# A change to a kernel

A Trainium2 kernel in raw Bass. Each change is traced through the code before it is run; then its result is given, and at the end why.

## The inputs

From the reference program:

~~~python
D_MODEL = 1024
BATCH = 1
SEQ = 512
DEPTH = 1
HEAD_DIM = 64
RWKV_HEADS = 16
RWKV_DIM = RWKV_HEADS * HEAD_DIM
DECAY_LORA = 64
AAA_LORA = 64
GATE_LORA = 160
GN_EPS = HEAD_DIM * 1e-5
RWKV_IN = 3 * RWKV_DIM + DECAY_LORA + AAA_LORA + GATE_LORA
DIL_GROUPS = ((128, 1), (512, 4), (2048, 16))
HEADS_PER_GROUP = 4
ATTN_HEADS = 3 * HEADS_PER_GROUP
ATTN_DIM = ATTN_HEADS * HEAD_DIM
ATTN_OUT_DIM = HEADS_PER_GROUP * HEAD_DIM
IN_SPLITS = (RWKV_DIM, RWKV_DIM, RWKV_DIM, DECAY_LORA, AAA_LORA, GATE_LORA,
             ATTN_DIM, ATTN_DIM, ATTN_DIM, D_MODEL, D_MODEL)
N_IN = RWKV_IN + 3 * ATTN_DIM + 2 * D_MODEL
MEM_LEN = 256
XATTN_HEADS = 4
XATTN_HEAD_DIM = D_MODEL // XATTN_HEADS
FFN_DIM = 4 * D_MODEL
NORM_EPS = 1e-6
DEPTH_2 = 2
F_WIDTH = D_MODEL
F_GROUP_DIM = 128
F_GROUPS = F_WIDTH // F_GROUP_DIM
RET_HEADS = 4
RET_DK = D_MODEL // RET_HEADS
RET_DV = D_MODEL // RET_HEADS
RET_QK = RET_HEADS * RET_DK
RET_V = RET_HEADS * RET_DV
CHUNK = 128
N_MOD = 6
def setup_inputs(seed=0):
    out = dict(first_inputs(seed))
    for name, value in second_inputs(seed + 1).items():
        if name != "x":
            out[name + "_2"] = value
    return out
def setup_inputs(seed=0):
    import zlib
    import numpy as np
    out = dict(_drawn_inputs(seed))
    spreads = {}
    factors = {'norm_mix_g': 3.945,
     'w2': 3.452,
     'a0': 4.133,
     'k_k': 5.35,
     'k_a': 3.173,
     'gn_w': 8.0,
     'gn_b': 8.0,
     'norm_x_g': 8.0,
     'norm_mem_g': 8.0,
     'norm_ffn_g': 3.089,
     'norm1_g_2': 7.319,
     'norm2_g_2': 6.045,
     'conv_b_2': 6.457,
     'final_g_2': 2.843}
    for name, (base, spread) in spreads.items():
        noise = np.random.default_rng([zlib.crc32(name.encode()), seed]).standard_normal(out[name].shape)
        drawn = base * np.exp(spread * noise) if base else spread * noise
        out[name] = __import__('jax').numpy.asarray(drawn.astype(out[name].dtype))
    for name, factor in factors.items():
        out[name] = (out[name] * factor).astype(out[name].dtype)
    return out
~~~

## The kernel

This version passes the check below. Parts that the changes do not touch are left out, as marked.

~~~python
import itertools
from contextlib import ExitStack
import numpy as np
import concourse.bass as bass
from concourse import mybir
P = 128
F32 = mybir.dt.float32
F32R = mybir.dt.float32r
ALU = mybir.AluOpType
ACT = mybir.ActivationFunctionType
AX_X = mybir.AxisListType.X
D = 1024
S = 512
M = 256
KT = D // P
# ... lines 16 to 23 left out
LAYERS = 2
RING, RAWS = 5, 3
# ... lines 26 to 29 left out
UNIT = 1024
# ... lines 31 to 33 left out
ADA_BLOCKS = LAYERS * ADA // (KT * ADA_GROUPS)
# ... lines 35 to 45 left out
for _l in range(LAYERS):
# ... lines 47 to 136 left out
        on, uses, nxt = {}, [0] * BANKS, 0
# ... lines 138 to 144 left out
    def split(self, name, buf, n, free_after, but=0):
# ... lines 146 to 153 left out
def make_plan():
# ... lines 155 to 186 left out
    before = "x_out"
# ... lines 188 to 191 left out
        before = f"down{c}"
    for l in range(LAYERS):
# ... lines 194 to 206 left out
        before = f"ret_out{l}"
# ... lines 208 to 214 left out
def build_program(nc, plan, ap, out):
# ... lines 216 to 225 left out
            UNIT_FREE[u] = ("tile_done", t + 1)
# ... lines 227 to 230 left out
    with ctx:
# ... lines 232 to 238 left out
        w_raw = sb("w_raw", [P, RAWS, UNIT])
        w_hi = sb("w_hi", [P, RING, UNIT], F32R)
        w_lo = sb("w_lo", [P, RING, UNIT], F32R)
# ... lines 242 to 383 left out
        COS = reset
        SIN = take(S)
        RET_AT = free_at[0]
        RQ = take(2, S)
        RKY = take(2, S)
        RV = take(TC, 256)
        RP = take(TC, S)
        RQ_LO, RK_LO = (arena_r[:, RET_AT + 2 * S * i:RET_AT + 2 * S * (i + 1)].rearrange("p (a s) -> p a s", s=S)
                        for i in range(2))
        RV_LO = arena_r[:, RET_AT + 4 * S:RET_AT + 6 * S].rearrange("p (a b) -> p a b", b=256)
        RP_LO = arena_r[:, RET_AT + 6 * S:RET_AT + 10 * S].rearrange("p (a s) -> p a s", s=S)
        ROT = take(4, S)
        STRIP = take(896)
        RG = take(2, S)
        RY = take(2, S)
        ret_shift = take(2 * TC)
        RV_NEXT = arena[:, 2 * KT * S:2 * KT * S + TC * 256].rearrange("p (a b) -> p a b", b=256)
        RQ_HI, RK_HI = acts["YA"][:, 0], acts["YA"][:, 1]
        RV_HI = squares_r[:, :, :]
        RP_HI = acts["A2"][:, :, KT - 2:KT, :]
        free_at[0] = base
        FRAW = take(2, 528)
        CONV = take(2, 2, S)
        y_scratch = nc.dram_tensor("y_scratch", (PAIRS - 1, P, S), F32).ap()
        mods = small[:, 0:2 * ADA]
        scaled = small[:, 2 * ADA:2 * ADA + 32]
        c_act = small[:, 4 * ADA:4 * ADA + ADA_CHUNKS]
        half_bias = small[:, 2 * ADA + 40:2 * ADA + 56]
        w_ends = small[:, 2 * ADA + 56:2 * ADA + 72].rearrange("p (a c) -> p a c", a=2)
        norm_sums = small[:, 2 * ADA + 32:2 * ADA + 40]
        value_sums = small[:, 2 * ADA + 80:2 * ADA + 88]
        both_gains = small[:, 2 * ADA + 72:2 * ADA + 80]
        spare = small[:, 4 * ADA - 1:4 * ADA]
        half_k_a, rest_k_a = small[:, 0:KT], small[:, KT:2 * KT]
        def shifts_of(l, i):
            return mods[:, ADA * l + 24 * i:ADA * l + 24 * i + KT]
        ADA_SPAN, ADA_LATE = 2 * FF1 - KT, 2
        def ada_units(i):
            return range(2 * ADA * i // ADA_SPAN, 2 * ADA * (i + 1) // ADA_SPAN)
        block = ctx.enter_context(nc.Block())
        def bank_of(t):
            return tiles[t]["bank"]
        def evacuated(eng, t):
            eng.wait_ge(sem(f"bank_free{bank_of(t)}"), tiles[t]["use"])
        def all_evacuated(eng, stage):
            for t in tiles[stages[stage][1] - 1]["on"].values():
                evacuated(eng, t)
        def unit_free(eng, u):
            signal, value = UNIT_FREE[u]
            eng.wait_ge(sem(signal), value)
        NOW = list(range(stages["qk1"][0], stages["v1"][1])), list(range(stages["lora"][0], stages["rkv0"][1]))
        SLOTS = [(8, 8, 0), (8, 8, 0), (8, 8, 8), (8, 8, 8), (4, 4, 0), (8, 4, 0), (4, 8, 0), (8, 8, 0)]
        def att_width(it):
            return ((it % TC + 1) * 2 + min(it % TC + 1, 2)) * P
        def turned_banks(it):
            return [(b, 512 * i, min(512, 2 * att_width(it) - 512 * i)) for i, b in enumerate((4, 5, 6, 0, 1))
                    if 512 * i < 2 * att_width(it)]
        def slot_pieces(it, part):
            n = sum(sum(x) for x in SLOTS[:it]) + sum(SLOTS[it][:part])
            return range(n, n + SLOTS[it][part])
        def slot_tiles(it, part):
            ts = NOW[0] + NOW[1]
            return [ts[n // KT] for n in slot_pieces(it, part) if n % KT == KT - 1]
        def units_until(end):
            at = {}
            for j, t in enumerate(NOW[0] + NOW[1]):
                for i, (u, _, _) in enumerate(tiles[t]["blocks"]):
                    at[u] = KT * j + i
            return max([min(at)] + [u + RING for u in at if at[u] <= end])
        assert sum(map(sum, SLOTS)) == KT * (len(NOW[0]) + len(NOW[1])) and sum(map(sum, SLOTS[:TC])) == KT * len(NOW[0])
        def tile_done(eng, t):
            eng.wait_ge(sem("tile_done"), t + 1)
        VALUE_UNITS = [b[0] for b in tiles[stages["mem_v"][0]]["blocks"][::2]] + [
            b[0] for b in tiles[stages["mem_v"][0] + 2]["blocks"][::2]]
        FOURIER_TILES = [t for l in range(LAYERS) for t in plan.gates[f"fourier_out{l}"][1]]
        SUM_UNITS, DIFFERENCE_UNITS = [], {}
        for l in range(LAYERS):
            for p in range(KT // 2):
                u, v = (tiles[plan.folded[l][what, p]]["blocks"][0][0] for what in ("even", "odd"))
                DIFFERENCE_UNITS[v] = len(SUM_UNITS)
# ... lines 464 to 469 stand in the diff
        def middle_columns(x):
            return x.rearrange("p (k f) -> p k f", f=P)[:, :, 0:KT]
        def low_made(eng, u):
            if u in BY_VECTOR:
                eng.wait_ge(sem("w_low_vector"), BY_VECTOR.index(u) + 1)
            else:
                eng.wait_ge(sem("w_low"), u + 1 - sum(1 for v in BY_VECTOR if v <= u))
        def weights_of(u):
            if u in SUM_UNITS:
                return W_SUMS[:, SUM_UNITS.index(u) % 2, :]
            if u in DIFFERENCE_UNITS:
                return W_DIFFERENCES[DIFFERENCE_UNITS[u] % 2]
            return w_raw[:, u % RAWS, :]
        STEPS = [("aB", "v"), ("bM", "v"), ("X0", "a"), ("P1", "v"), ("kM", "v"), ("D1", "v"), ("tV", "a"),
                 ("P2", "v"), ("X1", "a"), ("zz", "a"), ("D2", "v"), ("X2", "a"), ("P3", "v"), ("D3", "v"),
                 ("tK", "a"), ("P4", "v"), ("X3", "a"), ("D4", "v"), ("Z", "a"), ("X4", "a"), ("P5", "v"),
                 ("tA", "a"), ("D5", "v"), ("tB", "a"), ("X5", "a"), ("TAX", "a"), ("N", "v"), ("RM", "v"),
                 ("scan", "v"), ("Y", "a")]
        STEP_AT, EMPTIED = [], {}
        for p in range(PAIRS):
            for name, e in STEPS:
                if name != "zz" or p + 1 < PAIRS:
                    EMPTIED[name, p] = e, 1 + sum(1 for key in STEP_AT if EMPTIED[key][0] == e)
                    STEP_AT.append((name, p))
        STEP_NO = {key: n for n, key in enumerate(STEP_AT)}
        def emptied(eng, name, p):
            e, n = EMPTIED[name, p]
            eng.wait_ge(sem("rw_emptied_" + e), n)
        def made(eng, name, p):
            early = 1 if name == "aB" and p else 0
            late = 1 if name == "Y" and p + 1 < PAIRS else 0
            eng.wait_ge(sem("rw_made"), STEP_NO[name, p] + 1 - early + late)
        def slot_of(name, p):
            return psum[:, 3:5, :] if STEP_NO[name, p] % 2 else psum[:, 5:7, :]
        def in_columns(name, p, w):
            return slot_of(name, p)[:, :, 0:4 * w].rearrange("p b (d s) -> p b d s", s=w)
        def by_token(x):
            return x.rearrange("p d h s -> p h d s")
        def by_head(x):
            return x.rearrange("p (d r) s -> p r d s", r=2)
        HALVES = slice(0, CH), slice(CH, P)
        def state(c):
            return SC_[:, c, :] if c > 1 else NP_[:, 0, :]
        def by_chunk(a):
            return a.rearrange("p (c t) -> p c t", t=CH)
        SIDE = [(n, 0) for n in ("zw", "za", "kb")]
        for p in range(PAIRS + 1):
            for n, q in (("bo", p), ("ty", p - 1), ("ks", p + 1), ("zg", p - 1), ("kb", p + 1)):
                if 0 <= q < PAIRS:
                    SIDE.append((n, q))
        SIDE_AT = {}
        for n, key in enumerate(SIDE):
            SIDE_AT[key] = n
        def side_free(eng, name, p):
            if SIDE_AT[name, p]:
                eng.wait_ge(sem("side_emptied"), SIDE_AT[name, p])
        def side_made(eng, name, p):
            eng.wait_ge(sem("side_made"), sum(1 for n, _ in SIDE[:SIDE_AT[name, p] + 1] if n != "kb"))
        def rsqrt(n):
            return stats[:, n % 2, :]
        def beside(p):
            if p + 2 < PAIRS:
                return list(range(*stages[f"rkv{p + 2}"]))
            t = stages["gate_a"][0] + 4 * (p + 2 - PAIRS)
            return list(range(t, t + 4))
        NORMS = ["mix", "mem", "x", "ffn", "final", "n2_0", "n1_1", "n2_1", "out"]
        CLOSED = {"final": f"down{len(chunks_of(FF1)) - 1}"}
        for l in range(LAYERS):
            CLOSED[f"n2_{l}"] = f"out{l}"
            CLOSED["out" if l == LAYERS - 1 else f"n1_{l + 1}"] = f"ff_out{l}_{len(chunks_of(FF2)) - 1}"
        FULL = KT - TAIL
        def squares_before(name):
            return sum(FULL + 2 * TAIL if n in CLOSED else KT for n in NORMS[:NORMS.index(name)])
        def half_square(name, j, h):
            return squares_before(name) + FULL + TAIL * h + j - FULL
        def half_tile(name, j):
            return TAIL * list(CLOSED).index(name) + j - FULL
        LATE_AT, STAT_AT, CAST_AT = (1, 3, 5), 7, (0, 2, KT - 1)
        def half_cols(h):
            return slice(W2 * h, W2 * (h + 1))
# ... lines 550 to 557 left out
        def raw_free(eng, u):
            if u in SUM_UNITS:
                eng.wait_ge(sem("w_summed"), SUM_UNITS.index(u) + 1)
            elif u in DIFFERENCE_UNITS:
                eng.wait_ge(sem("w_summed"), DIFFERENCE_UNITS[u] + 1)
            else:
                low_made(eng, u)
        def normalised_half(q):
            for l in range(LAYERS):
# ... lines 567 to 588 left out
        for l in range(LAYERS):
# ... lines 590 to 600 left out
        def _(sp):
            first_up = min(u for u, _, _ in tiles[stages["up0"][0]]["blocks"])
            for u in range(n_units):
# ... lines 604 to 615 left out
                k = u % RAWS
                if u >= RAWS:
                    raw_free(sp, u - RAWS)
                if u == 0:
                    sp.dma_start(params[:, 0:KT], ap["params"][:, 0:KT]).then_inc(sem("ld_gain"), 16)
                sp.dma_start(w_raw[:, k, :], ap["weights"][u]).then_inc(sem(f"w_landed{k}"), 16)
# ... lines 622 to 634 left out
        def _(pool):
            done = [0]
            def low_weights(end):
                for u in range(done[0], min(end, n_units)):
                    if u in BY_VECTOR:
                        continue
                    k = u % RING
                    pool.wait_ge(sem("w_high" if u else "first_high"), u + 1)
                    if u >= RING:
                        unit_free(pool, u - RING)
                    if u in MIDDLE_UNITS:
                        nc.gpsimd.tensor_tensor(middle_columns(w_lo[:, k, :]), middle_columns(w_raw[:, u % RAWS, :]),
                                                middle_columns(w_hi[:, k, :].bitcast(F32)), ALU.subtract).then_inc(sem("w_low"), 1)
                        continue
                    for c in range(0, UNIT, UNIT // 4):
                        if u == 0 and c == UNIT // 2:
                            pool.wait_ge(sem("w_high"), 1)
                        cols = slice(c, c + UNIT // 4)
                        ins = nc.gpsimd.tensor_tensor(w_lo[:, k, cols], weights_of(u)[:, cols], w_hi[:, k, cols].bitcast(F32),
                                                      ALU.subtract)
                        if u < 2 and c < UNIT - UNIT // 4:
                            ins.then_inc(sem("first_low"), 1)
                    ins.then_inc(sem("w_low"), 1)
                done[0] = max(done[0], min(end, n_units))
            nc.gpsimd.memset(exponent[:], -0.5).then_inc(sem("exponent_set"), 1)
            pool.wait_ge(sem("exponent_set"), 1)
            low_weights(4)
            pool.wait_ge(sem("sq_used"), KT - 1)
            for r, (t, cols, *ahead) in enumerate(REQUESTS):
                ahead = ahead[0] if ahead else AHEAD
                low_weights(max(u for u, _, _ in tiles[t]["blocks"]) + 1 + ahead if t is not None else AHEAD)
# ... lines 666 to 670 left out
            low_weights(n_units)
# ... lines 672 to 676 left out
        def _(pe):
            seen = {"low": 0, "weights": 0, "folded": 0, "spectrum": 0}
            def tile(t, first_conv, n=S, only=None, half=None, norm=None, scaled=True, inside=None):
# ... lines 680 to 688 left out
                for i, (u, col, k) in enumerate(T["blocks"]):
# ... lines 690 to 704 left out
                    if T["rows"]:
                        w = T["width"]
                        xs = [src[:, q, k, T["token"] * P:(T["token"] + 1) * P] for q in range(2)]
                        wh, wl = w_hi[:, s, col:col + w], w_lo[:, s, col:col + w]
# ... lines 709 to 712 left out
                    else:
                        wh, wl = w_hi[:, s, col:col + P], w_lo[:, s, col:col + P]
# ... lines 715 to 724 left out
                    mm.then_inc(sem("tile_done"), 1)
                elif last and norm:
                    mm.then_inc(sem("half_done"), 1)
            def folded_tile(l, what):
# ... lines 729 to 732 left out
                for i, (u, col, k) in enumerate(T["blocks"]):
# ... lines 734 to 740 left out
                    wh, wl = w_hi[:, s, col:col + m], w_lo[:, s, col:col + m]
# ... lines 742 to 745 left out
                mm.then_inc(sem("tile_done"), 1)
            def fourier_tile(i):
# ... lines 748 to 752 left out
                for n, (u, col, k) in enumerate(T["blocks"]):
# ... lines 754 to 762 left out
                    wh, wl = w_hi[:, s, col:col + P], w_lo[:, s, col:col + P]
# ... lines 764 to 770 left out
                    sem("tile_done"), 1)
# ... lines 772 to 1371 left out
            for l in range(LAYERS):
# ... lines 1373 to 1492 left out
                for c, _ in enumerate(chunks_of(FF2)):
# ... lines 1494 to 1499 left out
                    else:
                        closing(f"ff_out{l}_{c}", f"ff{l}_{c}", "out" if l == LAYERS - 1 else f"n1_{l + 1}", 2)
# ... lines 1502 to 1508 left out
        def _(act):
# ... lines 1510 to 1523 left out
            def cast_to(last):
                while ahead[0] <= last:
                    u, k = ahead[0], ahead[0] % RING
                    if u in SUM_UNITS:
                        act.wait_ge(sem("w_summed"), SUM_UNITS.index(u) + 1)
                    elif u in DIFFERENCE_UNITS:
                        act.wait_ge(sem("w_summed"), DIFFERENCE_UNITS[u] + 1)
                    else:
                        act.wait_ge(sem(f"w_landed{u % RAWS}"), 16 * (u // RAWS + 1))
                    if u >= RING:
                        unit_free(act, u - RING)
                    x, y = w_hi[:, k, :], weights_of(u)
# ... lines 1536 to 1624 left out
            for j in range(KT):
# ... lines 1626 to 1629 left out
                if j == 1:
                    act.wait_ge(sem("w_landed0"), 16)
                    nc.scalar.copy(w_hi[:, 0, UNIT // 2:UNIT], w_raw[:, 0, UNIT // 2:UNIT]).then_inc(sem("w_high"), 1)
# ... lines 1633 to 1948 left out
            for l in range(LAYERS):
# ... lines 1950 to 1979 left out
                def high_spectrum(p):
                    act.wait_ge(sem("f_made"), KT // 2 * l + p + 1)
                    if p == 2:
                        low_made(act, SUM_UNITS[(KT + KT // 2) * l + 3] + 1)
# ... lines 1984 to 1996 left out
                cast_to(SUM_UNITS[(KT + KT // 2) * l])
                folded_high(6)
                cast_to(SUM_UNITS[(KT + KT // 2) * l] + 1)
# ... lines 2000 to 2023 left out
                cast_to(SUM_UNITS[(KT + KT // 2) * l + KT // 2 + 2])
# ... lines 2025 to 2031 left out
                for j in range(KT):
# ... lines 2033 to 2035 left out
                    if j < 4:
                        cast_to(SUM_UNITS[(KT + KT // 2) * l + KT // 2 + 4 + j])
# ... lines 2038 to 2102 left out
                            rotated_high(hd + 1, 1, RK_HI, RKY)
                            take_values(hd + 1)
                        else:
                            take_next_values(hd + 1)
                            rotated_high(hd + 1, 1, RK_HI, RKY)
                    for d in range(2):
                        high(splits[f"ret{l}"][0] + 2 * hd + d)
                gates(plan.gates[f"ret_out{l}"][0])
                for j in range(KT):
                    if j >= KT - 2:
                        cast_opening(f"out{l}", j - (KT - 3))
                    high(splits[f"m{l}"][0] + j, src=MERGED[:, j, :])
                closing(f"n2_{l}", f"ff_in{l}_0")
                high_halves(f"n2_{l}", f"n2_{l}", f"ff_in{l}_0", shifts_of(l, 1))
                for c, (a, n) in enumerate(chunks_of(FF2)):
                    t0 = stages[f"ff_in{l}_{c}"][0]
                    q = splits[f"ff{l}_{c}"][0]
                    for j in range(n):
                        i = FF2 * l + a + j
                        for half in range(2):
                            if 2 * i + half >= 2:
                                act.wait_ge(sem("conv_done"), 2 * i + half - 1)
                            take_tile(t0 + 2 * j + half, FRAW[:, half, 8:8 + S])
                        act.wait_ge(sem("conv_done"), 2 * i + 1)
                        done(nc.scalar.activation(CONV[:, i % 2, 0, :], CONV[:, i % 2, 0, :], ACT.Gelu), "gelu")
                        if j:
                            high(q + j - 1)
                    high(q + n - 1)
                    t0 = stages[f"ff_out{l}_{c}"][0]
                    if c < len(chunks_of(FF2)) - 1:
                        for t in range(t0, t0 + 8):
                            follow(t)
                    elif l < LAYERS - 1:
                        closing(f"n1_{l + 1}", f"fourier_in{l + 1}")
                    else:
                        closing("out")
                        for j in range(FULL + 1, KT):
                            square_half("out", j, 1)
                        follow(len(tiles) - 1)
            for j in range(POOL_FROM, KT):
                x = H[:, j, half_cols(1)]
                done(nc.scalar.activation(x, x, ACT.Identity, scale=prm("g_out", j)), "y_gained")
            act.wait_ge(sem("spread_again"), 1)
            act.wait_ge(sem("y_gained"), KT - POOL_FROM)
            nc.scalar.copy(LAST_INVERSE, banks[6][:, half_cols(0)]).then_inc(sem("inverse_copied"), 1)
            for j0, j1 in ((POOL_FROM, KT - 1), (KT - 1, KT)):
                act.wait_ge(sem("y_done_pool"), j1 - POOL_FROM)
                act.dma_start(out[:, j0:j1, half_cols(1)], H[:, j0:j1, half_cols(1)]).then_inc(sem("stored_last"), 16)
        @block.vector
        def _(dve):
            counts = {}
            V_ = nc.vector
            def do(ins, signal="vector_step", value=None):
                if value is None:
                    value = counts[signal] = counts.get(signal, 0) + 1
                ins.then_inc(sem(signal), 1)
                dve.wait_ge(sem(signal), value)
            def take_tile(t, make_op):
                tile_done(dve, t)
                do(make_op(banks[bank_of(t)]), f"bank_free{bank_of(t)}", tiles[t]["use"])
            def take_low(t, dst, high, n=S, scale=None):
                counts["xa_high"] = counts.get("xa_high", 0) + 1
                dve.wait_ge(sem("xa_high"), counts["xa_high"])
                if scale is None:
                    take_tile(t, lambda b: V_.tensor_tensor(dst, b[:, 0:n], high.bitcast(F32), ALU.subtract))
                else:
                    take_tile(t, lambda b: V_.scalar_tensor_tensor(dst, b[:, 0:n], scale, high.bitcast(F32), ALU.mult,
                                                                   ALU.subtract))
            def low(q, shift=None, src=None):
                buf, j, _, cols = conv[q]
                if splits["n_mem"][0] <= q < splits["n_mem"][1]:
                    cols = slice(0, M)
                dve.wait_ge(sem("high_done"), q + 1)
                o, h = acts[buf][:, 1, j, cols], acts[buf][:, 0, j, cols].bitcast(F32)
                x = split_source(q, cols) if src is None else src
                if shift is None:
                    do(V_.tensor_tensor(o, x, h, ALU.subtract), "low_done")
                else:
                    do(V_.scalar_tensor_tensor(o, x, shift, h, ALU.add, ALU.subtract), "low_done")
            def low_weights(u):
# ... lines 2183 to 2189 stand in the diff
                    make_op(q - q0, tmp[:, q % 2, :])
                    if q - q0 in weights:
                        low_weights(weights[q - q0])
                    beside(q - q0)
                    if q > q0:
                        low(q - 1, None if shifts is None else shifts[:, q - 1 - q0:q - q0])
                low(q1 - 1, None if shifts is None else shifts[:, q1 - 1 - q0:q1 - q0])
            def statistic(src, count, cols, eps):
                r = counts.get("stats_ready", 0)
                if r >= 2:
                    dve.wait_ge(sem("spread"), r - 1)
                if eps is None:
                    do(V_.tensor_scalar(rsqrt(r)[:, 0:cols], src, count, None, ALU.max), "stats_ready")
                else:
                    do(V_.tensor_scalar(rsqrt(r)[:, 0:cols], src, 1.0 / count, eps, ALU.mult, ALU.add), "stats_ready")
            def spread_out():
                dve.wait_ge(sem("spread"), counts["stats_ready"])
            def add_squares(name, j, n=S):
                s = squares_before(name) + j
                if 0 <= j < KT - 1:
                    dve.wait_ge(sem("sq_ready"), s + 1)
                    o, x = square_sum[:, 0:n], squares[:, s % 2, 0:n]
                    do(V_.tensor_copy(o, x) if j == 0 else V_.tensor_tensor(o, o, x, ALU.add), "sq_used", s + 1)
            def add_half_squares(name, j, h):
                s = half_square(name, j, h)
                dve.wait_ge(sem("sq_ready"), s + 1)
                o = square_sum[:, half_cols(h)]
                do(V_.tensor_tensor(o, o, squares[:, s % 2, half_cols(h)], ALU.add), "sq_used", s + 1)
                if name == "final":
                    add_scaled(s - squares_before(name), half_cols(h))
            def add_scaled(s, cols):
                dve.wait_ge(sem("scaled_sq_ready"), s + 1)
                o, x = scaled_square_sum[:, cols], scaled_squares[:, s % 2, cols]
                do(V_.tensor_tensor(o, o, x, ALU.add) if s else V_.tensor_copy(o, x), "scaled_sq_used", s + 1)
            def final_statistic(h):
                if h:
                    dve.wait_ge(sem("scaled_sq_used"), FULL + TAIL * (h + 1))
                r, c0 = counts["stats_ready"], TC // 2 * h
                dve.wait_ge(sem("spread"), r - 1)
                one, two = rsqrt(r)[:, 0:TC // 2], rsqrt(r)[:, TC // 2:TC]
                do(V_.tensor_scalar(one, half_bank(h)[:, c0:c0 + TC // 2], 1.0 / D, EPS, ALU.mult, ALU.add))
                do(V_.reciprocal(two, one))
                do(V_.scalar_tensor_tensor(two, half_bank(h)[:, TC + c0:TC + c0 + TC // 2], 1.0 / D, two, ALU.mult, ALU.mult))
                do(V_.tensor_scalar(two, two, EPS, None, ALU.add), "stats_ready")
            def half_statistic(name, h):
                if h:
                    dve.wait_ge(sem("sq_used"), half_square(name, KT - 1, h) + 1)
                else:
                    dve.wait_ge(sem("first_half_summed"), list(CLOSED).index(name) + 1)
                if name == "final":
                    final_statistic(h)
                    return
                statistic(half_bank(h)[:, TC // 2 * h:TC // 2 * (h + 1)], D, TC // 2, EPS)
            def spread_of(name):
                if name == "final":
                    r = counts["stats_ready"] - 1
                    dve.wait_ge(sem("inverse_ready"), r + 1)
                    one, two = rsqrt(r)[:, 0:TC // 2], rsqrt(r)[:, TC // 2:TC]
                    do(V_.tensor_tensor(two, two, one, ALU.mult), "both_inverses")
                spread_out()
            def add_half(name, j, h, scale):
                t = stages[CLOSED[name]][0] + j
                x, y = H[:, j, half_cols(h)], banks[bank_of(t)][:, half_cols(h)]
                if h:
                    tile_done(dve, t)
                else:
                    dve.wait_ge(sem("half_done"), half_tile(name, j) + 1)
                ins = (V_.tensor_tensor(x, x, y, ALU.add) if scale is None else
                       V_.scalar_tensor_tensor(x, y, scale, x, ALU.mult, ALU.add))
                do(ins, *((f"bank_free{bank_of(t)}", tiles[t]["use"]) if h else ("half_taken", half_tile(name, j) + 1)))
            def closing(name, scale, behind=lambda j: None):
                t0 = stages[CLOSED[name]][0]
                for j in range(FULL + 1):
                    if j:
                        add_squares(name, j - 1)
                        if name == "final":
                            add_scaled(j - 1, slice(0, S))
                    if j < FULL:
                        add_to_h(t0 + j, j, scale(j))
                    else:
# ... lines 2270 to 2320 left out
            dve.wait_ge(sem("w_landed0"), 16)
            do(V_.tensor_copy(w_hi[:, 0, 0:UNIT // 2], w_raw[:, 0, 0:UNIT // 2]), "first_high")
            dve.wait_ge(sem("ld_gain"), 16)
            for j in range(KT):
                dve.wait_ge(sem("x_high"), j + 1)
                do(V_.scalar_tensor_tensor(acts["A2"][:, 1, j, :], H[:, j, :], prm("g_mix", j),
                                           acts["A2"][:, 0, j, :].bitcast(F32), ALU.mult, ALU.subtract), "x_low")
# ... lines 2328 to 2351 left out
            def difference(t, i):
                evacuated(dve, t)
                raw = RAW[:, i % 2, :]
                do(V_.tensor_tensor(DIFF, raw[:, 7:7 + S], raw[:, 8:8 + S], ALU.subtract))
# ... lines 2356 to 2423 left out
            def sums_before(p):
                do(V_.tensor_tensor(WX, CS, SW, ALU.subtract), "rw_cs")
# ... lines 2426 to 2464 left out
            def low_products(p):
                dve.wait_ge(sem("rk_high"), p + 1)
                do(V_.tensor_tensor(RKL, RK, RKH.bitcast(F32), ALU.subtract), "rk_low")
            def low_gate_inputs():
                dve.wait_ge(sem("gate_inputs_high"), 1)
                do(V_.tensor_tensor(GD_LO, GD[:, 0, :], GD_HI[:, 0, :].bitcast(F32), ALU.subtract))
                rows = slice(32, 64)
                do(V_.tensor_tensor(GD_HI[rows, 1, :], GD[rows, 1, :], GD_HI[rows, 1, :].bitcast(F32), ALU.subtract))
            def low_gate_weights(p):
                dve.wait_ge(sem("lw_g_high"), p + 1)
                do(V_.tensor_tensor(LW_G_LO, LW_G[:, 0, :], LW_G_HI[:, 0, :].bitcast(F32), ALU.subtract))
                rows = slice(64, 96)
                do(V_.tensor_tensor(LW_G_HI[rows, 1, :], LW_G[rows, 1, :], LW_G_HI[rows, 1, :].bitcast(F32), ALU.subtract),
# ... lines 2478 to 2719 left out
            split_all("n_x", lambda j, d: scaled_by(d, H[:, j, :], prm("g_x", j), "tmp_ready"),
                      weights={1: BY_VECTOR[0], 5: BY_VECTOR[1], 7: BY_VECTOR[2]}, beside=beside_norm)
# ... lines 2722 to 2725 left out
            for hd in range(XH):
# ... lines 2727 to 2737 left out
                for m in range(2):
                    dve.wait_ge(sem("x_turned"), 2 * hd + m + 1)
                    do(V_.tensor_tensor(XPT_LO[:, m, :], banks[6 + m][:], XPT_HI[:, m, :].bitcast(F32), ALU.subtract),
# ... lines 2741 to 2750 left out
            def weighted_low(j):
                dve.wait_ge(sem("high_done"), splits["n_ffn"][0] + j + 1)
                do(V_.scalar_tensor_tensor(acts["A1"][:, 1, j, :], H[:, j, :], prm("g_ffn", j),
                                           acts["A1"][:, 0, j, :].bitcast(F32), ALU.mult, ALU.subtract), "low_done")
# ... lines 2755 to 2781 left out
            for c, _ in enumerate(chunks_of(FF1)):
# ... lines 2783 to 2789 left out
                def behind(j):
                    modulate(16 * c + 8 + j)
                    l = 16 * c + 8 + j - (ADA_SPAN + ADA_LATE + 2)
                    if 0 <= l < LAYERS:
# ... lines 2794 to 2800 left out
                    if l == LAYERS:
# ... lines 2802 to 2806 left out
                        add_to_h(stages[f"down{c}"][0] + j, j)
                        behind(j)
            for l in range(LAYERS):
                def mod(which, j):
                    return mods[:, ADA * l + 8 * which + j:ADA * l + 8 * which + j + 1]
                def gain(i):
                    return lambda j: scaled[:, 16 * l + 8 * i + j:16 * l + 8 * i + j + 1]
                do(V_.tensor_scalar(TWICE, shifts_of(l, 0), 2.0, None, ALU.mult))
                for x in (FIRST_HALF, SECOND_HALF):
                    do(V_.tensor_scalar(x[:, :, W2], shifts_of(l, 0), -1.0, None, ALU.mult))
                def fold(j):
                    x, y, o = FIRST_HALF[:, j, :], SECOND_HALF[:, j, ::-1], tmp[:, j % 2, :]
                    do(V_.scalar_tensor_tensor(o[:, 0:HALF_WAVES], x, TWICE[:, j:j + 1], y, ALU.add, ALU.add))
                    do(V_.tensor_tensor(o[:, HALF_WAVES:S], x[:, 1:W2], y[:, 1:W2], ALU.subtract), "nf_ready")
                def folded_low(j):
                    dve.wait_ge(sem("nf_high"), KT * l + j + 1)
                    do(V_.tensor_tensor(acts["A2"][:, 1, j, :], tmp[:, j % 2, :], acts["A2"][:, 0, j, :].bitcast(F32),
                                        ALU.subtract), "nf_low")
                def sums_free(i):
                    if i >= 2:
                        low_made(dve, SUM_UNITS[i - 2])
                def input_sums(p):
                    i = (KT + KT // 2) * l + p
                    u = SUM_UNITS[i]
                    for v in (u, u + 1):
                        dve.wait_ge(sem(f"w_landed{v % RAWS}"), 16 * (v // RAWS + 1))
                    sums_free(i)
                    x, y = w_raw[:, u % RAWS, :], w_raw[:, (u + 1) % RAWS, :]
                    do(V_.tensor_tensor(W_SUMS[:, i % 2, :], x, y, ALU.add))
                    if p >= 2:
                        low_made(dve, SUM_UNITS[i - 2] + 1)
                    do(V_.tensor_tensor(W_DIFFERENCES[i % 2], x, y, ALU.subtract), "w_summed")
                def output_sums(j):
                    i = (KT + KT // 2) * l + KT // 2 + j
                    u = SUM_UNITS[i]
                    dve.wait_ge(sem(f"w_landed{u % RAWS}"), 16 * (u // RAWS + 1))
                    sums_free(i)
                    raw, h = w_raw[:, u % RAWS, :], UNIT // 2
                    do(V_.tensor_tensor(W_SUMS[:, i % 2, 0:h], raw[:, 0:h], raw[:, h:UNIT], ALU.add))
                    do(V_.tensor_tensor(W_SUMS[:, i % 2, h:UNIT], raw[:, 0:h], raw[:, h:UNIT], ALU.subtract), "w_summed")
                if l:
                    split_halves(f"n1_{l}", f"n1_{l}", lambda j: mods[:, ADA * (l - 1) + 40 + j:ADA * (l - 1) + 41 + j],
                                 gain(0), shifts_of(l, 0))
                else:
                    split_halves("n1_0", "final", lambda j: None, lambda j: both_gains[:, j:j + 1], shifts_of(0, 0))
                do(V_.memset(XS[:, :, 0:1], 0.0))
                for j in range(KT):
                    fold(j)
                    if j:
                        folded_low(j - 1)
                    if j == 5:
                        input_sums(0)
                folded_low(KT - 1)
                input_sums(1)
                def low_spectrum(p):
                    dve.wait_ge(sem("f_high"), KT // 2 * l + p + 1)
                    do(V_.tensor_tensor(spectrum[:, 1, p, :], banks[6 + p % 2][:], spectrum[:, 0, p, :].bitcast(F32),
                                        ALU.subtract), "f_low")
                def residual(j):
                    if l == 0:
                        dve.wait_ge(sem("residual_copied"), 1)
                        do(V_.scalar_tensor_tensor(H[:, j, :], H[:, j, :], prm("g_final", j), square_sum[:], ALU.mult,
                                                   ALU.mult))
                def features(p):
                    n = KT // 2 * l + p
                    dve.wait_ge(sem("middle_signed"), l + 1)
                    dve.wait_ge(sem("f_feat"), n + 1)
                    if n >= 2:
                        dve.wait_ge(sem("f_made"), n - 1)
                    def with_middle(dst, src, b, rows=slice(0, P)):
                        m = MIDDLE[rows, b, 2 * p:2 * p + 2, :].unsqueeze(2).to_broadcast([rows.stop, 2, CH // 2, 2])
                        x = src.rearrange("p (g r c) -> p g r c", g=2, c=2)
                        return V_.tensor_tensor(dst.rearrange("p (g r c) -> p g r c", g=2, c=2), x, m, ALU.add)
                    for b in range(2):
                        x = banks[4][:, WAVES * b:WAVES * (b + 1)]
                        do(with_middle(PF[:, p % 2, b, :], x[:, 0:P], b))
                        do(V_.tensor_tensor(PF_TOP[:, b, 2 * p:2 * p + 2], x[:, P:WAVES], MIDDLE[:, b, 2 * p:2 * p + 2, 0], ALU.add))
                    x = banks[4][0:1, 2 * WAVES:3 * WAVES]
                    dve.wait_ge(sem("f_sines"), n + 1)
                    do(with_middle(PF[0:1, p % 2, 2, :], x[:, 0:P], 2, slice(0, 1)))
# ... lines 2887 to 2892 stand in the diff
                residual(0)
                residual(1)
                low_spectrum(0)
                features(1)
                rows = slice(64, 96)
                dve.wait_ge(sem("f_rows_rounded"), l + 1)
                do(V_.tensor_tensor(NYQUIST_W[rows, :], nyquist_raw[rows, :], NYQUIST_W[rows, :].bitcast(F32), ALU.subtract),
                   "f_rows_low")
                do(V_.memset(UF[:, :, 0:1], 0.0))
                do(V_.memset(UF[:, :, S // 2:HALF_WAVES], 0.0))
                residual(2)
                residual(3)
                output_sums(0)
                low_spectrum(1)
                features(2)
                output_sums(1)
                output_sums(2)
                low_spectrum(2)
                features(3)
                output_sums(3)
                output_sums(4)
                low_spectrum(3)
                dve.wait_ge(sem("f_rows_high"), 2 * (l + 1))
                do(V_.tensor_tensor(NYQUIST[32:32 + KT, 0:HALF_WAVES], banks[4][0:KT, 0:HALF_WAVES],
                                    NYQUIST[0:KT, 0:HALF_WAVES].bitcast(F32), ALU.subtract), "f_rows")
                output_sums(5)
                ahead = {3: (6,), 4: (7,)}
                for j in range(KT):
                    for i in ahead.get(j, ()):
                        output_sums(i)
                    t, dst = FOURIER_TILES[KT * l + j], MERGED[:, j, :]
                    even, odd = banks[bank_of(t)], UF[:, j % 2, :]
                    dve.wait_ge(sem("odd_copied"), KT * l + j + 1)
                    do(V_.tensor_tensor(JOINED[:, 0:HALF_WAVES], even[:, 0:HALF_WAVES], odd[:, 0:HALF_WAVES], ALU.add))
                    do(V_.tensor_tensor(JOINED[:, HALF_WAVES:S], even[:, 255:0:-1], odd[:, 255:0:-1], ALU.subtract),
                       f"bank_free{bank_of(t)}", tiles[t]["use"])
                    evacuated(dve, plan.gates[f"fourier_out{l}"][0][j])
                    do(V_.tensor_tensor(dst, dst, JOINED, ALU.mult), "f_joined")
                for j in range(4, KT):
                    residual(j)
                def rotate(hd, what, dst):
                    t0 = stages[f"ret_{what}{l}_{hd}"][0]
                    b0, b1 = banks[bank_of(t0)], banks[bank_of(t0 + 1)]
                    tile_done(dve, t0 + 1)
                    do(V_.tensor_tensor(ROT[:, 0, :], b0[:], COS, ALU.mult))
                    do(V_.tensor_tensor(ROT[:, 1, :], b1[:], SIN, ALU.mult))
                    do(V_.tensor_tensor(dst[:, 0, :], ROT[:, 0, :], ROT[:, 1, :], ALU.subtract))
                    take_tile(t0, lambda b: V_.tensor_tensor(ROT[:, 0, :], b[:], SIN, ALU.mult))
                    take_tile(t0 + 1, lambda b: V_.tensor_tensor(ROT[:, 1, :], b[:], COS, ALU.mult))
                    do(V_.tensor_tensor(dst[:, 1, :], ROT[:, 0, :], ROT[:, 1, :], ALU.add), "rotated")
                def rest(count, dst, x, hi):
                    dve.wait_ge(sem("ret_high"), count)
                    do(V_.tensor_tensor(dst, x, hi.bitcast(F32), ALU.subtract), "ret_low")
                def query_rest(hd):
                    rest(5 * (XH * l + hd) + 1, RQ_LO, RQ, RQ_HI)
                def key_rest(hd):
                    rest(5 * (XH * l + hd) + 2 + hd % 2, RK_LO, RKY, RK_HI)
                def value_rest(hd):
                    rest(5 * (XH * l + hd) + 3 - hd % 2, RV_LO, RV_NEXT if hd % 2 else RV, RV_HI)
                dve.wait_ge(sem("ret_tables"), 32 * (l + 1))
                rotate(0, "q", RQ)
                rotate(0, "k", RKY)
                query_rest(0)
                key_rest(0)
                value_rest(0)
                for hd in range(XH):
                    n = XH * l + hd
                    dve.wait_ge(sem("strip_landed"), 16 * (n + 1))
                    for c in range(TC):
                        dve.wait_ge(sem("ret_raw"), TC * n + c + 1)
                        do(V_.tensor_tensor(RP[:, c, :], banks[4 + c % 2][:], STRIP[:, 384 - P * c:896 - P * c],
                                            ALU.mult), "ret_masked")
                    for i in range(2):
                        rest(5 * n + 4 + i, RP_LO[:, 2 * i:2 * i + 2, :], RP[:, 2 * i:2 * i + 2, :], RP_HI[:, i])
                    if hd + 1 < XH:
                        rotate(hd + 1, "q", RQ)
                    dve.wait_ge(sem("ret_sq"), 2 * n + 2)
                    do(V_.tensor_tensor(ROT[:, 2, :], ROT[:, 2, :], ROT[:, 3, :], ALU.add), "ret_sq_sum")
                    dve.wait_ge(sem("ret_var"), n + 1)
                    statistic(banks[5][:, 0:TC], 256, TC, EPS)
# ... lines 2973 to 3000 left out
                for c, (a, n_hidden) in enumerate(chunks_of(FF2)):
# ... lines 3002 to 3015 left out
                    if c == len(chunks_of(FF2)) - 1:
                        closing("out" if l == LAYERS - 1 else f"n1_{l + 1}", lambda j: mod(5, j))
# ... lines 3018 to 3090 left out
def lay_out(inputs, plan):
# ... lines 3092 to 3106 left out
    nyquist = np.zeros((LAYERS, P, UNIT), x["w_fourier_2"].dtype)
    for i in range(3):
        nyquist[:, 32 * i:32 * i + KT, :] = x["w_fourier_2"][:, P * np.arange(KT) + CH, :]
    four = np.zeros((LAYERS, D, KT * P + P), w_in.dtype)
# ... lines 3111 to 3131 left out
    ada = x["ada_w_2"].reshape(LAYERS, ADA_CHUNKS, ADA_ROWS, ADA * P).transpose(1, 2, 0, 3)
    ada = ada.reshape(ADA_CHUNKS, ADA_ROWS, ADA_BLOCKS, ADA_GROUPS, UNIT).transpose(2, 0, 3, 1, 4)
    ada = ada.reshape(LAYERS * ADA, P, UNIT)
# ... lines 3135 to 3144 left out
    for l in range(LAYERS):
# ... lines 3146 to 3167 left out
~~~

## The check

Each version is built for the chip and then run in the instruction-level simulator with its race detector on. The run must end, and the outputs must be finite and agree with the reference within bounds. A version can fail by a data race, a semaphore race, a deadlock, NaN or inf, wrong values, a read of memory that it has not written, or a refusal by the build. The simulator fills memory that was never written with NaN and refuses most reads of bytes that still belong to an earlier tile. The race detector takes semaphore waits and drains, with what follows from them, as order. Queue order serves between TensorE's matmuls and transposes, except in the row-tile case below; on another engine it does not order a compute instruction's write after an earlier compute instruction's read, whatever the distance. It also counts as data races, when nothing orders them, two engines on one PSUM bank and 32-partition quadrant, reads included; two matmuls from different row tiles of one tiling mode into one bank and quadrant; and two Pool instructions in which different Q7 cores both read or both write the same 16 partitions, the cores being counted from each operand's start partition. A wait on an engine's compute instruction covers its earlier compute instructions. Most reads of SBUF or PSUM bytes last written under another tensor's name are refused, padding included.

## Change 1, to the kernel above

~~~diff
--- before.py
+++ after.py
@@ -464,6 +464,7 @@
                 SUM_UNITS.append(u)
             SUM_UNITS += [tiles[t]["blocks"][0][0] for t in plan.gates[f"fourier_out{l}"][1]]
         BY_VECTOR = [VALUE_UNITS[3], VALUE_UNITS[6], tiles[stages["x_q"][0] + 1]["blocks"][0][0]]
+        BY_VECTOR += [SUM_UNITS[(KT + KT // 2) * l + 1] for l in range(LAYERS)]
         GATE_UNITS = [tiles[plan.gates[f"fourier_out{l}"][0][KT - 1]]["blocks"][0][0] for l in range(LAYERS)]
         OPENING_GATES = [tiles[plan.gates[f"fourier_out{l}"][0][5]]["blocks"][0][0] for l in range(LAYERS)]
         MIDDLE_UNITS = [tiles[plan.folded[l]["middle"]]["blocks"][0][0] for l in range(LAYERS)]
@@ -2183,7 +2184,7 @@
                 k = u % RING
                 dve.wait_ge(sem("w_high"), u + 1)
                 unit_free(dve, u - RING)
-                do(V_.tensor_tensor(w_lo[:, k, :], w_raw[:, u % RAWS, :], w_hi[:, k, :].bitcast(F32), ALU.subtract), "w_low_vector")
+                do(V_.tensor_tensor(w_lo[:, k, :], weights_of(u), w_hi[:, k, :].bitcast(F32), ALU.subtract), "w_low_vector")
             def split_all(split, make_op, shifts=None, weights={}, beside=lambda j: None):
                 q0, q1 = splits[split]
                 for q in range(q0, q1):
@@ -2887,6 +2888,7 @@
                     do(V_.tensor_tensor(PF_TOP_LAST[0:1, 2 * p:2 * p + 2], x[:, P:WAVES], MIDDLE[0:1, 2, 2 * p:2 * p + 2, 0],
                                         ALU.add), "f_features")
                 do(V_.memset(NYQUIST.bitcast(F32), 0.0), "f_zeroed")
+                low_weights(SUM_UNITS[(KT + KT // 2) * l + 1])
                 input_sums(2)
                 features(0)
                 input_sums(3)
~~~

### Trace

1. The hunks, in order.
   - Hunk 1: `BY_VECTOR` gains `SUM_UNITS[1]` and `SUM_UNITS[13]` (`KT + KT // 2` is 12). This moves Pool's skip test, `low_made`, and semaphores `w_low` and `w_low_vector`.
   - Hunk 2: the vector `low_weights` reads `weights_of(u)` in place of `w_raw[:, u % RAWS, :]`.
   - Hunk 3: one vector `low_weights` per layer, between the `f_zeroed` memset and `input_sums(2)`. It touches `w_hi`, `w_lo` and `W_SUMS`.

2. Is `SUM_UNITS` complete where it is indexed? The addition stands after the loop over `LAYERS`. Each layer appends 4 even units and 8 `fourier_out` units, 24 in all, so 1 and 13 exist and are the even units of p = 1. Call layer 0's p = 0 unit u0 and its p = 1 unit u1. `input_sums` itself takes `u` and `u + 1` as the even and odd pair.

3. Does hunk 2 disturb the three old units? They are value units and an `x_q` unit. If they are in neither sum list, `weights_of` falls through to `w_raw[:, u % RAWS, :]`, the old operand. For u1 it returns `W_SUMS[:, 1 % 2, :]`; for index 13 also slot 1. Pool previously read that same view in four column pieces, and ACT's cast uses it whole. The operands are full-partition SBUF tensors, with the F32R output and `bitcast(F32)` form already used in this function. No PSUM is involved.

4. Who wrote `W_SUMS` slot 1? `input_sums(1)` runs after `folded_low(KT - 1)` and writes `W_SUMS[:, i % 2, :]` with i = 1 or 13. Its `do` waits for completion on DVE. The second `do` increments `w_summed` to i + 1, namely 2 or 14. ACT's cast waits `SUM_UNITS.index(u) + 1`, the same 2 or 14. The new call waits `w_high` at u1 + 1, so both factors exist.

5. Can slot 1 be overwritten too soon? The next writer is `input_sums(3)`, i = 3, whose `sums_free(3)` calls `low_made(dve, SUM_UNITS[1])`. That now takes the `w_low_vector` branch with index 3, value 4. The new `do` is the fourth increment: the three `n_x` calls come first. Layer 1 gives 5. DVE has also waited for ACT's cast through `w_high`, so ACT's read is ordered before the overwrite.

6. Do the `w_low` counts still match? Pool does `if u in BY_VECTOR: continue`, so it gives one increment fewer after u1. `low_made` subtracts every `v <= u`. For u1 + 1 in layer 0 the subtraction is 4 if the three earlier units precede it; in layer 1, 5. Both sides lose the same increments. `w_low_vector` is raised by DVE alone, in list order.

7. Does `w_lo` reuse stay ordered? DVE waits `unit_free(dve, u - RING)` before writing slot `u1 % 5`; Pool waits `unit_free(pool, u1)` before writing u1 + 5. The PE waits for u1 are left out (690 to 704, 734 to 740). The old vector units already need a split by `low_made`, but the folded tiles' wait cannot be read here.

8. Does anything lean on Pool having finished u1? `raw_free` uses `w_summed` for sum units. ACT's `low_made(act, SUM_UNITS[(KT + KT // 2) * l + 3] + 1)` waits for a Pool count at a later odd unit. That unit's differences come from `input_sums(3)`, which follows the new call on DVE and reaches Pool through `w_summed` and ACT's `w_high`. The order survives by that chain.

9. Can the new wait close a cycle? DVE now waits for ACT's cast of u1 before `input_sums(2)` and `features(0)`. ACT needs `w_summed` 2, given already, and `unit_free(u1 - 5)`. `input_sums(2)` already waited for lows of u0 and u0 + 1, so ACT had to pass `cast_to(SUM_UNITS[(KT + KT // 2) * l] + 1)` regardless. The cast of u1 falls in 2000 to 2023, left out. If it stood behind `high_spectrum(0)`, which waits `f_made`, the DVE could wait for its own later features. The printed lines show no such placement. The old `input_sums(3)` needed u1's low part only after `features(0)`, so that old wait does not close the question.

10. Could Pool be stuck by the skip? It proceeds to u1 + 1, whose difference was made by `input_sums(1)`; `w_high` at that unit comes from ACT. No Pool wait on `w_low_vector` is printed.

11. The forecast is a pass. Data order and counts close. The riskiest access is DVE's read of `W_SUMS` slot 1, closed by `dve.wait_ge(sem("w_high"), u + 1)` and the preceding `input_sums(1)`. The remaining danger is a deadlock if the unseen cast of u1 comes after a wait on spectrum work.

Verdict before the run: it passes the check (chance of passing: 70 in 100).

### Result

The version passed the check. It also gave the right result on a Trainium2 chip.

## Why change 1 passed

A near version failed with a data race:

~~~text
RaceCondition: Single-core race (core 0)
READ(w_raw) without proper synchronization with prior op WRITE(w_raw) that updates w_landed0 to 1024, but this READ only waited on w_landed0 >= 1008. The prior op is SDMA packets on HWDGE queue of SP (qSPDynamicHW) engines 0,1,2,3,4,5,6,7,8,9,10,11,12,13,14,15 (#293 on engine 0).
Prior Instruction I-626 :  SP DMACopy wait:S[w_summed]>=2 out=[dt.float32@w_raw_set:[[3072, 128], [1, 1024]]] in=[dt.float32@in_weights_set+24772608:[[1024, 128], [1, 1024]]] queue=qSPDynamicHW mode=Copy oob_is_err=True cce_op=AluOpType.bypass single_packet=False ant_dge_precooked=True  update:S[w_landed0]+=16
[cut]
~~~

From that version to this one:

~~~diff
--- before.py
+++ after.py
@@ -2185,5 +2185,5 @@
                 dve.wait_ge(sem("w_high"), u + 1)
                 unit_free(dve, u - RING)
-                do(V_.tensor_tensor(w_lo[:, k, :], w_raw[:, u % RAWS, :], w_hi[:, k, :].bitcast(F32), ALU.subtract), "w_low_vector")
+                do(V_.tensor_tensor(w_lo[:, k, :], weights_of(u), w_hi[:, k, :].bitcast(F32), ALU.subtract), "w_low_vector")
             def split_all(split, make_op, shifts=None, weights={}, beside=lambda j: None):
                 q0, q1 = splits[split]
~~~

The change could most easily have broken at the operand of the vector subtraction. For a unit in `SUM_UNITS`, `raw_free` lets SP refill the raw slot on `w_summed`, with no wait for the low part. `weights_of(u)` keeps it right: it returns `W_SUMS[:, 1, :]`, written by `input_sums(1)` and next overwritten by `input_sums(3)`, whose `sums_free` waits for `w_low_vector` at 4 or 5.

The near version read `w_raw[:, u % RAWS, :]`. Its message names I-626, an SP copy waiting `w_summed` >= 2. Offset 24772608 over 131072 elements is unit 189, slot 0, and `w_landed0` 1024 is 16 * 64, the same unit. The slot held unit 186, landed at 1008. In `raw_free` a wait for 2 fits `SUM_UNITS[1]` and its odd partner alike. The only line that differs is the vector subtraction, which reads the slot of `SUM_UNITS[1]`; so unit 186 is `SUM_UNITS[1]`, and the unnamed READ is that subtraction, which nothing orders against the refill. It would also have subtracted from the raw weights and not their sum (not run as a value check).

The old line was safe for the first three units of `BY_VECTOR`: outside the sum lists, `raw_free` goes to `low_made`, so the refill waits for `w_low_vector`. The deciding rule, that a read needs a wait ordering it against the refill, is the message's; the missing wait is in the code.

The trace in hindsight. The forecast was right. Steps 3 to 5 decided it: the operand is `W_SUMS` slot 1, made before the read and held until the low part is counted. Step 8 quotes that `raw_free` uses `w_summed` for sum units but does not draw from it that the old raw operand would race with the refill; that is the risk hunk 2 removes. Step 7 (the PE waits) and step 9 (where ACT casts the unit) rested on left-out lines. The pass settles the open deadlock of step 9 and the missing order suspected in step 7 for this simulated build; the chip run gave the right result as well.

To carry over. When a low-part computation moves to another engine for units whose sums are precomputed, check which signal frees the raw buffer, and that the moved code reads the buffer whose overwrite waits for that low part.
